# A change to a kernel

A Trainium2 kernel in raw Bass. Each change is traced through the code before it is run; then its result is given, and at the end why.

## The inputs

From the reference program:

~~~python
D_MODEL = 1024
BATCH = 1
SEQ = 1024
DEPTH = 1
D_MIX = D_MODEL
RWKV_HEAD = 64
RWKV_HEADS = 8
RWKV_WIDTH = RWKV_HEADS * RWKV_HEAD
DECAY_LORA = 64
ICLR_LORA = 64
GATE_LORA = 128
MLA_HEADS = 8
MLA_NOPE = 64
MLA_ROPE = 32
MLA_V = 64
MLA_WIDTH = MLA_HEADS * MLA_V
Q_LORA = 384
KV_LORA = 256
ROPE_BASE = 10000.0
ATTN_BLOCK = 128
D_FF = 4 * D_MODEL
ALPHA = (2 * DEPTH) ** 0.25
BETA = (8 * DEPTH) ** -0.25
LN_EPS = 1e-5
RMS_EPS = 1e-6
GN_EPS = 64e-5
RWKV_SPLITS = [RWKV_WIDTH, RWKV_WIDTH, RWKV_WIDTH, DECAY_LORA, ICLR_LORA, GATE_LORA]
MLA_SPLITS = [Q_LORA, KV_LORA, MLA_ROPE]
RWKV_COLS = sum(RWKV_SPLITS)
MLA_COLS = sum(MLA_SPLITS)
IN_COLS = RWKV_COLS + MLA_COLS
kernel_name = "hymba_rwkv7_mla_deepnorm_layer"
_drawn_inputs = setup_inputs
def setup_inputs(seed: int = 0) -> dict:
    key = jax.random.key(seed)
    ks = jax.random.split(key, 26)
    f32 = jnp.float32
    nrm = lambda k, shape, s: jax.random.normal(k, shape, f32) * s
    L = DEPTH
    x = jax.random.normal(ks[0], (BATCH, SEQ, D_MODEL), f32)
    offset = jax.random.randint(ks[1], (BATCH, 1), 0, 4096, dtype=jnp.int32)
    positions = (offset + jnp.arange(SEQ, dtype=jnp.int32)[None, :]).astype(jnp.int32)
    return {
        "x": x,
        "positions": positions,
        "w_in": nrm(ks[2], (L, D_MODEL, IN_COLS), D_MODEL ** -0.5),
        "shift_mu": jax.random.uniform(ks[3], (L, RWKV_COLS), f32),
        "decay_w0": jax.random.uniform(ks[4], (L, RWKV_WIDTH), f32, -5.0, 1.0),
        "decay_w2": nrm(ks[5], (L, DECAY_LORA, RWKV_WIDTH), 0.1),
        "iclr_a0": nrm(ks[6], (L, RWKV_WIDTH), 0.5),
        "iclr_a2": nrm(ks[7], (L, ICLR_LORA, RWKV_WIDTH), 0.1),
        "gate_g2": nrm(ks[8], (L, GATE_LORA, RWKV_WIDTH), GATE_LORA ** -0.5),
        "k_k": 0.85 + nrm(ks[9], (L, RWKV_WIDTH), 0.05),
        "k_a": 1.0 + nrm(ks[10], (L, RWKV_WIDTH), 0.05),
        "r_k": nrm(ks[11], (L, RWKV_HEADS, RWKV_HEAD), 0.1),
        "lnx_g": 1.0 + nrm(ks[12], (L, RWKV_WIDTH), 0.1),
        "lnx_b": nrm(ks[13], (L, RWKV_WIDTH), 0.01),
        "q_norm_g": 1.0 + nrm(ks[14], (L, Q_LORA), 0.1),
        "w_uq": nrm(ks[15], (L, Q_LORA, MLA_HEADS * (MLA_NOPE + MLA_ROPE)), Q_LORA ** -0.5),
        "kv_norm_g": 1.0 + nrm(ks[16], (L, KV_LORA), 0.1),
        "w_ukv": nrm(ks[17], (L, KV_LORA, MLA_HEADS * (MLA_NOPE + MLA_V)), KV_LORA ** -0.5),
        "w_out": nrm(ks[18], (L, D_MIX, D_MODEL), BETA * D_MIX ** -0.5),
        "ln1_g": 1.0 + nrm(ks[19], (L, D_MODEL), 0.1),
        "ln1_b": nrm(ks[20], (L, D_MODEL), 0.01),
        "w_ffn1": nrm(ks[21], (L, D_MODEL, D_FF), D_MODEL ** -0.5),
        "w_ffn2": nrm(ks[22], (L, D_FF, D_MODEL), BETA * D_FF ** -0.5),
        "ln2_g": 1.0 + nrm(ks[23], (L, D_MODEL), 0.1),
        "ln2_b": nrm(ks[24], (L, D_MODEL), 0.01),
    }
def setup_inputs(seed=0):
    import zlib
    import numpy as np
    out = dict(_drawn_inputs(seed))
    spreads = {}
    factors = {'decay_w2': 5.632,
     'k_k': 61.592,
     'k_a': 17.667,
     'lnx_g': 8.275,
     'lnx_b': 64.0,
     'q_norm_g': 8.0,
     'kv_norm_g': 7.917,
     'ln1_b': 5.671,
     'ln2_b': 5.711}
    for name, (base, spread) in spreads.items():
        noise = np.random.default_rng([zlib.crc32(name.encode()), seed]).standard_normal(out[name].shape)
        drawn = base * np.exp(spread * noise) if base else spread * noise
        out[name] = __import__('jax').numpy.asarray(drawn.astype(out[name].dtype))
    for name, factor in factors.items():
        out[name] = (out[name] * factor).astype(out[name].dtype)
    return out
~~~

## The kernel

This version passes the check below. Parts that the changes do not touch are left out, as marked.

~~~python
from contextlib import ExitStack
import numpy as np
import concourse.bass as bass
from concourse import mybir
ALU = mybir.AluOpType
ACT = mybir.ActivationFunctionType
F32 = mybir.dt.float32
F32R = mybir.dt.float32r
I32 = mybir.dt.int32
AX_X = mybir.AxisListType.X
P = 128
D = 1024
S = 1024
KT = D // P
TT = S // P
HALF = 512
# ... lines 17 to 20 left out
RT = RW // P
# ... lines 22 to 25 left out
DFF = 4096
ALPHA = 2.0 ** 0.25
LN_EPS, RMS_EPS, GN_EPS = 1e-5, 1e-6, 64e-5
CH = 64
NC_ = S // CH
# ... lines 31 to 71 left out
    def at(self, name, kb, shape, dtype=F32):
        return self.nc.alloc_sbuf_tensor_at(name, shape, dtype, offset=BASE + int(kb * KB))
def sems(nc, ctx, *names):
    return [ctx.enter_context(nc.semaphore(n)) for n in names]
# ... lines 76 to 113 left out
def input_projection(nc, mem, k, t, x, w_in, positions):
# ... lines 115 to 128 left out
    k.lat_hi = [mem.at(f"latent_hi{c}", kb, [P, S], F32R) for c, kb in enumerate((38, 42, 46, 50, 114))]
    k.lat_lo = [mem.at(f"latent_lo{c}", kb, [P, S], F32R) for c, kb in enumerate((94, 98, 102, 14, 18))]
# ... lines 131 to 137 stand in the diff
    root = [mem.at(f"latent_root{n}", 26 + 4 * n, [P, S]) for n in range(2)]
    turns = mem.at("turns", 34, [P, S])
    pos = mem.at("positions", 10, [P, S], I32)
    key_square = [mem.at(f"key_square{c}", kb, [P, S]) for c, kb in enumerate((82, 82, 106, 110))]
    rotating = [mem.at(f"slab{j}", 106 + 4 * j, [P, S]) for j in range(2)]
    w_lora = mem.at("w_lora", 70, [P, 2, RW])
    logw = mem.at("logw", 22, [P, NC_, CH])
# ... lines 145 to 159 left out
    SUM_BANK = (0, 0, 2, 2)
# ... lines 161 to 170 left out
    sums = lambda c: ps[:, SUM_BANK[c], 0:RT * TT * 2].rearrange("p (c t h) -> p c t h", c=RT, t=TT)
# ... lines 172 to 175 left out
    with ExitStack() as ctx:
# ... lines 177 to 657 left out
        def _(pool):
            G = nc.gpsimd
            def widen(c):
# ... lines 661 to 663 left out
                G.tensor_copy(out, src).then_inc(wide_done, 1)
            def blend(c):
                pool.wait_ge(key_rate, c + 1)
                pool.wait_ge(kk_done, c + 1)
                G.tensor_tensor(hT[:, T_K + c, :], hT[:, T_K + c, :], rate[:], ALU.mult).then_inc(blend_done, 1)
            def undecay_beta(c):
                pool.wait_ge(decayed, 2 * c + 2)
                pool.wait_ge(beta_done, c + 1)
                G.tensor_tensor(beta[c % 2][:], beta[c % 2][:], undecay[:], ALU.mult).then_inc(beta_ready, 1)
# ... lines 673 to 676 left out
def mla(nc, mem, k, t):
# ... lines 678 to 686 left out
    k_lo = [mem.at(f"k_lo{z}", 154 + 16 * z, [P, S], F32R) for z in range(SETS)]
# ... lines 688 to 696 stand in the diff
    k.first_tiles = [mem.at(n, 115 + j, [P, RT, CH]) for j, n in enumerate(("inverse_t_0", "inverse_0", "low_t_0"))]
    k.first_decay, k.first_undecay, k.first_kd, k.first_rd = (
        mem.at(n, 86 + j, [P, RT, CH]) for j, n in enumerate(("decay_0", "undecay_0", "k_undecayed_0", "r_decayed_0")))
# ... lines 700 to 706 stand in the diff
    rot_raw = mem.at("rot_raw", 6, [P, S])
# ... lines 708 to 720 left out
    dram = lambda name, shape: nc.dram_tensor(name, shape, F32, kind="Internal").ap()
    nope_d, rope_d, key_d = ([dram(f"{n}_d{j}", [NH * rows, S]) for j in range(2)]
                             for n, rows in (("nope", HD), ("rope", ROPE), ("kn", HD)))
    clear_parts = [rows[a:min(a + P, rows.shape[0]), :]
                   for rows in (x.rearrange("(a d) -> a d", d=HALF) for x in (k.inv_d, k.inv_t_d))
                   for a in range(0, rows.shape[0], P)]
    A, O = (0, 1), (6, 7)
    T = ((2, 3), (4, 5))
    PAIRS = ((4, 5), (6, 7), (2, 3))
    flat = lambda pair, rows=slice(0, P): ps[rows, pair[0]:pair[0] + 2, :].rearrange("p b n -> p (b n)")
# ... lines 731 to 736 stand in the diff
    LATE_TURNS = {0: ("late", None), 1: (None, 7), 2: (6, 5), 3: (4, 3), 4: (2, 1), 5: (0, None), 6: (None, "m")}
# ... lines 738 to 746 left out
    STAGED = (("key", 0), ("nope", 0), ("rope", 0), ("nope", 1), ("key", 1), LATE[1], ("rope", 1))\
        + tuple(LATE[h] for h in (2, 3, 4))
    STAGE = {name: (n % 2, n) for n, name in enumerate(STAGED)}
# ... lines 750 to 774 left out
    with ExitStack() as ctx:
        solve_in, solve_done, x_out, small_in, first_in = sems(
# ... lines 777 to 782 left out
        late_made, rot_out, turn_in, turned, rot_sum, staged_hi, staged_lo, values_taken = sems(
# ... lines 784 to 795 left out
        def _(sp):
# ... lines 797 to 799 left out
            def turn(i):
                sp.wait_ge(rot_out, i + 1)
                if i:
                    sp.wait_ge(rot_sum, i)
# ... lines 804 to 806 left out
            def stage_leaves(name):
                j, n = STAGE[name]
                sp.wait_ge(staged_hi, n + 1)
# ... lines 810 to 813 left out
            def load(h):
                z = h % SETS
                for name in (("nope", h // 2), ("key", h // 2), ("rope", h // 4)):
                    sp.wait_ge(stage_out[STAGE[name][0]], moved(name))
# ... lines 818 to 828 left out
            sp.wait_ge(zeroed, 1)
# ... lines 830 to 836 stand in the diff
                    stage_leaves(LATE[h + 1])
                if h == 0:
                    stage_leaves(("rope", 1))
                if h + SETS < NH:
                    load(h + SETS)
                if h == 4:
                    for j in range(2):
                        sp.wait_ge(stage_out[j], moved(STAGED[len(STAGED) - 2 + j]))
                    sp.wait_ge(late_made, len(LATE))
# ... lines 846 to 848 left out
                    for p in range(2):
                        own = slice(64 * p, 64 * p + 64)
                        sp.dma_start(k.own_merge[own, :, :], t["merge"][own, :, own]).then_inc(small_in, 16)
# ... lines 852 to 867 stand in the diff
# ... lines 868 to 872 left out
                if h == 2:
                    sp.wait_ge(zeros_out, 16 * len(clear_parts))
                    sp.wait_ge(late_made, len(LATE))
# ... lines 876 to 885 left out
        def _(pe):
            mm = nc.tensor.matmul
            def left(name):
# ... lines 889 to 893 left out
                else:
                    pe.wait_ge(staged_lo, STAGE[name][1] + 1)
# ... lines 896 to 1029 left out
        def _(act):
# ... lines 1031 to 1036 left out
            def stage_product(name):
# ... lines 1038 to 1041 left out
                A_(stage_hi[j][:], flat(PAIRS[pair]), ACT.Copy).then_inc(staged_hi, 1)
            def stage_late(h):
                j = stage_free(LATE[h])
                act.wait_ge(late_made, h)
                A_(stage_hi[j][:], flat(A), ACT.Copy).then_inc(staged_hi, 1)
            def stage_rope(i):
                j = stage_free(("rope", i))
                act.wait_ge(rot_sum, i + 1)
                A_(stage_hi[j][:], rope_a[:], ACT.Copy).then_inc(staged_hi, 1)
            def rotary_out(i):
# ... lines 1052 to 1054 left out
                if i:
                    act.wait_ge(turn_in, P * i)
                    act.wait_ge(rot_sum, i)
# ... lines 1058 to 1068 left out
            def sweep(h, more):
                late = h + 1 in LATE
                for kt in range(TT):
# ... lines 1072 to 1080 left out
                    if more and kt == (6 if late else 5):
# ... lines 1082 to 1088 stand in the diff
                    return
# ... lines 1090 to 1117 left out
        def _(dve):
# ... lines 1119 to 1189 left out
            def own_leaves():
                rows, tile = lo64, RT - 1
                dve.wait_ge(inverted, 4 * (NH - 1))
# ... lines 1193 to 1198 stand in the diff
                for b in range(2):
# ... lines 1200 to 1207 left out
        def _(pool):
            G = nc.gpsimd
            def head_leaves(h):
# ... lines 1211 to 1213 left out
                G.tensor_tensor(k.att_out[:], k.att_v[:], k.att_sum[:], ALU.mult).then_inc(y_ready, 1)
# ... lines 1215 to 1218 left out
                G.tensor_tensor(k.att_lo[:], k.att_out[:], k.att_hi[:].bitcast(F32), ALU.subtract).then_inc(y_split, 1)
            G.memset(zeros[:], 0.0).then_inc(zeroed, 1)
            pool.wait_ge(zeroed, 1)
            for z in range(SETS):
                G.memset(k_hi[z][ONE, :].bitcast(F32), 1.0)
                G.memset(k_lo[z][ONE, :].bitcast(F32), 0.0)
                last = G.memset(q_lo[z][ONE, :].bitcast(F32), 0.0)
            last.then_inc(consts_set, 1)
            pool.wait_ge(consts_set, 1)
            G.memset(v_all[:, :, :, 1, :].rearrange("p t i d -> p (t i) d"), 1.0).then_inc(ones_set, 1)
# ... lines 1229 to 1235 stand in the diff
                    step.wait()
                    rest = solve[:, :, 0:j, j + 1:SB]
                    step.mark(G.tensor_tensor(rest, rest, part, ALU.add))
                    step.wait()
# ... lines 1240 to 1253 stand in the diff
def spread_stats(nc, outs, wide, ident):
    for tt in range(TT):
# ... lines 1256 to 1262 stand in the diff
    k.later, k.w_out = t["gate_g2"], t["w_out"]
def rwkv_chunks(nc, mem, k):
    ident, ps = k.ident, k.ps
    hT, cum, kk_all, beta, mask, merge = k.hT, k.cum_all, k.kk_all, k.beta_all, k.mask, k.own_merge
    at = [118.0]
    def new(name, shape, dtype=F32, copies=1):
# ... lines 1269 to 1283 left out
    inv_t, inv, low_t = ([first] + new(name, tile, copies=2)
# ... lines 1285 to 1289 left out
    prod = new("product", tile)
    rhs = new("rhs", tile)
    state_sum = new("state_sum", tile)
# ... lines 1293 to 1311 stand in the diff
        base_in = sems(nc, ctx, "d_base_in0", "d_base_in1", "d_base_in2")
# ... lines 1313 to 1339 left out
        def _(pe):
            mm = nc.tensor.matmul
            def rhs_step(n):
# ... lines 1343 to 1354 left out
                                  start=False, stop=True)
# ... lines 1356 to 1362 stand in the diff
                                  start=True, stop=True)
# ... lines 1364 to 1389 left out
            def scores_step(m):
                q, a = m % 2, m % 3
                if m >= 1:
                    pe.wait_ge(kd_ready, m)
                    pe.wait_ge(rd_ready, m)
                    pe.wait_ge(sc_ready, m)
                for c in range(RT):
                    for p in range(2):
                        mm(ps[own[p], B_KS, cols(2 * c + A_)], kd[q][own[p], c, :], kk_all[own[p], c, now(m)],
                           start=True, stop=True)
                    for p in range(2):
                        mm(ps[own[p], B_KS, cols(2 * c + R)], kd[q][own[p], c, :], rd[a][own[p], c, :],
                           start=True, stop=True)
                    for p in range(2):
                        last = mm(ps[own[p], B_B, cols(c)], beta[own[p], c, now(m)], rd[a][own[p], c, :],
                                  start=True, stop=True)
                last.then_inc(scores_mm, 1)
            def transposes(m):
                q = m % 2
                if m >= 1:
                    pe.wait_ge(tok_ready, m)
                else:
                    pe.wait_ge(sums_left, 2)
                    pe.wait_ge(values_left, 2)
                for c in range(RT):
                    for p in range(2):
                        mm(ps[own[p], B_BKT, cols(B * RT + c)], beta[own[p], c, now(m)], k.eye[own[p], :],
                           start=True, stop=True)
                    for p in range(2):
                        mm(ps[own[p], B_BKT, cols(K * RT + c)], kd[q][own[p], c, :], k.eye[own[p], :],
                           start=True, stop=True)
                if m == 0:
                    pe.wait_ge(centred, 1)
                if m % 4 == 0:
                    pe.wait_ge(v_in[m // 4], 16)
                for c in range(RT):
                    for p in range(2):
                        last = mm(ps[own[p], B_V, cols(c)], hT[own[p], T_V + c, now(m)], centre[own[p], :],
                                  start=True, stop=True)
                last.then_inc(tr_done, 1)
            def product(bank, lhsT, rhs_of, at=0):
                for c in range(RT):
                    for p in range(2):
                        last = mm(ps[own[p], bank, cols(at + c)], lhsT[own[p], c, :], rhs_of[own[p], c, :],
                                  start=True, stop=True)
                return last
            def stage(m, chain, ahead):
                n, z = m - 1, m % 3
                if ahead and m:
                    pe.wait_ge(base_in[z], 96 * (m // 3 + (z > 0)))
# ... lines 1440 to 1467 stand in the diff
            for m in range(NC_ + 1):
                stage(m, m > 0, m < NC_)
        @block.scalar
        def _(act):
# ... lines 1472 to 1478 left out
            def product_out(n):
                act.wait_ge(t1_mm, n + 1)
                if n >= 1:
                    act.wait_ge(xt_mm, n)
                A(prod[:], view(B_T1), ACT.Copy).then_inc(t1_out, 1)
            def u_step(n):
# ... lines 1485 to 1487 left out
                A(u[:], view(B_SA), ACT.Copy).then_inc(sa_ready, 1)
            def y_leave(n):
                act.wait_ge(y_mm, n + 1)
                A(y_all[:, :, now(n)], view(B_RY, at=Y0), ACT.Copy).then_inc(y_out, 1)
            def tokens_step(m):
                act.wait_ge(tr_done, m + 1)
                if m >= 2:
                    act.wait_ge(y_mm, m - 1)
                A(v_tok[m % 2][:], view(B_V), ACT.Copy).then_inc(v_ready, 1)
                A(bk_tok[m % 2][:].rearrange("p a c n -> p (a c) n"), view(B_BKT, 2 * RT), ACT.Copy)\
                    .then_inc(tok_ready, 1)
            A(k.att_sum[own[0], :], ps[own[0], B_BKT, :], ACT.Copy).then_inc(sums_left, 1)
            A(k.att_v[own[0], :], ps[own[1], B_BKT, :], ACT.Copy).then_inc(values_left, 1)
            product_out(0)
# ... lines 1502 to 1518 stand in the diff
# ... lines 1519 to 1525 left out
            def rhs_out(n):
# ... lines 1527 to 1529 left out
                V.tensor_copy(rhs[:], view(B_RY)).then_inc(rhs_ready, 1)
            def state_out(n):
                dve.wait_ge(s_mm, n + 1)
                step.mark(V.tensor_tensor(state_sum[:], state[n % 2][:], view(B_SA), ALU.add))
                step.wait()
                if n >= 1:
                    dve.wait_ge(y_mm, n)
# ... lines 1537 to 1545 stand in the diff
                if m >= 2:
                    dve.wait_ge(y_mm, m - 1)
                both = mask[:].rearrange("p (o n) -> p o n", o=1).to_broadcast([P, RT, P])
                until = mask[:, CH:P].rearrange("p (o n) -> p o n", o=1).to_broadcast([P, RT, CH])
                V.tensor_tensor(ks[q][:].rearrange("p c a t -> p c (a t)"),
                                ps[:, B_KS, :].rearrange("p (c n) -> p c n", n=P), both, ALU.mult)
                V.tensor_tensor(bs[q][:], view(B_B), until, ALU.mult).then_inc(sc_ready, 1)
# ... lines 1553 to 1575 left out
            mask_step(0)
# ... lines 1577 to 1594 stand in the diff
                    invert_sums(m - 1)
# ... lines 1596 to 1598 left out
        def _(pool):
            G = nc.gpsimd
# ... lines 1601 to 1616 left out
def mix_ffn(nc, mem, k, t, out):
    ps, x1, ident = k.ps, k.x1, k.ident
    HK = KT // 2
    NU = DFF // (2 * P)
    NP = NU // 2
    LO, HI = slice(0, HALF), slice(HALF, S)
    dram = lambda name, shape: nc.dram_tensor(name, shape, F32, kind="Internal").ap()
    HIDDEN = ("h11", "h21", "h22", "s1", "s2", "s3", "s4")
    hid_d = {n: dram(f"hid_{n}", [P, NU, HALF]) for n in HIDDEN}
# ... lines 1626 to 1666 left out
    def quarters(kb, i, first=0):
# ... lines 1668 to 1673 left out
    def pieces(tag, *spec):
        made, where = [], {}
        for i, (names, raw, hi, lo) in enumerate(spec):
            shape = [P, len(names), HALF]
            if raw is None:
                raw = mem.at(f"w{tag}_{i}_raw", lo, shape)[:]
            made.append((raw, mem.at(f"w{tag}_{i}_hi", hi, shape, F32R), mem.at(f"w{tag}_{i}_lo", lo, shape, F32R)))
            where.update({n: (i, j) for j, n in enumerate(names)})
        return made, where
    A12_, S12_, S34_ = ("a11", "a12"), ("s1", "s2"), ("s3", "s4")
    first_set = pieces("0", (A12_, quarters(190, 0), 198, 190), (("a21", "a22"), quarters(190, 1), 202, 194))
    second_set = pieces("1", (A12_, quarters(46, 0), 42, 46), (("a21", "a22"), quarters(46, 1), 38, 50))
# ... lines 1686 to 1692 stand in the diff
    wset = lambda u: (first_set, second_set, third_set)[u] if u < 3 else (even_set, odd_set)[u % 2]
# ... lines 1694 to 1712 left out
    S_NAMES = ("s1", "s2", "s3", "s4")
    def hidden(u, name):
        if u < PLAIN and name[0] == "h":
            return first_relu[RELU[u, name]]
        return hid[("h11", "h12", "h21", "h22")[S_NAMES.index(name)]] if u == 0 else hid[name]
# ... lines 1718 to 1720 left out
    STAGE = ((190, 194, 198, 202), (174, 178, 182, 70), (6, 10, 14, 18), (22, 26, 30, 34), (38, 42, 46, 50), (74, 78, 82, 86))
# ... lines 1722 to 1737 left out
    A_OF = ("h11", "s1", "s2", "s3", "h22", "s4", "h21")
# ... lines 1739 to 1749 left out
    with ExitStack() as ctx:
# ... lines 1751 to 1760 left out
        w1_in, hi_w, lo_w, sums_w, prod, copied, sums_c, hid_done, sums_h = sems(
# ... lines 1762 to 1767 stand in the diff
            "g_copied", "g_read", "g_based", "g_added")
# ... lines 1769 to 1778 left out
        def _(sp):
# ... lines 1780 to 1789 left out
            sp.dma_start(gain1[:], t["ln"][0:1, :].to_broadcast([P, D])).then_inc(rows_in, 16)
            sp.dma_start(bias1[:], t["ln"][1:2, :].to_broadcast([P, D])).then_inc(rows_in, 16)
            def load1(u):
                if u == 2:
                    sp.dma_start(third[:, 0:2, :, :].rearrange("p c k m -> p (c k) m"), t["w_ffn1"][u]).then_inc(w1_in, 16)
                    sp.dma_start(third[:, 2, :, :], t["w_ffn1"][u + NU][:, 0:HK, :]).then_inc(w1_in, 16)
                    sp.dma_start(third_a22[:], t["w_ffn1"][u + NU][:, HK:KT, :]).then_inc(w1_in, 16)
                    return
                for i in range(2):
                    sp.dma_start(landing(u)[:, i, :, :], t["w_ffn1"][u + NU * i]).then_inc(w1_in, 16)
            def spill(u, *which):
                for name, done, count in which:
                    sp.wait_ge(done, 4 * u + count)
                    sp.dma_start(hid_d[name][:, u, :], hidden(u, name)[:]).then_inc(spilled[name], 16)
            SUMS = (("s1", sums_h, 1), ("s3", sums_h, 2), ("s2", sums_h, 3), ("s4", sums_h, 4))
            def load2(q):
                i, p = divmod(q, NP)
# ... lines 1807 to 1813 stand in the diff
# ... lines 1814 to 1837 left out
            sp.wait_ge(hi_w, split_base(2) + 1)
# ... lines 1839 to 1845 stand in the diff
                    sp.wait_ge(lo_w, split_base(u + 1) + 2)
                    sp.wait_ge(sums_w, 4 * u)
                    load1(u + 2)
                if u == NU - 1:
                    sp.wait_ge(prod, 7 * (NU - 1 - PLAIN))
                    sp.wait_ge(lo_w, split_base(NU))
                    sp.wait_ge(sums_w, 4 * (NU - PLAIN))
                    load2(0)
                    load2(1)
                    sp.wait_ge(prod, prods(u, "p5"))
# ... lines 1856 to 1858 left out
                if u == NU - 1:
                    sp.wait_ge(prod, prods(u, "p2"))
                    load2(3)
                spill(u, ("h21", hid_done, 4))
            spill(NU - 1, *SUMS)
            sp.wait_ge(prod, 7 * (NU - PLAIN))
# ... lines 1865 to 1871 stand in the diff
                        sp.dma_start(slot[:, p, :, :], t["w_ffn2"][p][:, :, LO]).then_inc(slot_in, 16)
# ... lines 1873 to 1875 left out
                if q == 20:
                    sp.wait_ge(hid_done, 4 * NU)
                    sp.dma_start(gain2[:], t["ln"][2:3, :].to_broadcast([P, D])).then_inc(rows2_in, 16)
                    sp.dma_start(bias2[:], t["ln"][3:4, :].to_broadcast([P, D])).then_inc(rows2_in, 16)
# ... lines 1880 to 2100 left out
        def _(act):
# ... lines 2102 to 2228 left out
            for u in range(PLAIN, NU):
                nxt = u + 1
                if nxt < NU:
                    act.wait_ge(w1_in, landed_by(nxt))
                    if nxt > 3:
                        act.wait_ge(prod, 7 * (nxt - 3))
                    w_high(nxt, 0)
                if u > PLAIN:
                    act.wait_ge(sums_c, 7 * (u - 3) + 6)
                act.wait_ge(prod, prods(u, "p1"))
                A(p1_sb[:], ps[:, bank_of(u, "p1"), :], COPY).then_inc(copied, 1)
# ... lines 2240 to 2245 stand in the diff
                    for q in range(4):
# ... lines 2247 to 2266 left out
        def _(dve):
# ... lines 2268 to 2388 left out
            def low_t(n, kt):
# ... lines 2390 to 2415 left out
            def added(u, name, dst, part):
                dve.wait_ge(prod, prods(u, name))
# ... lines 2418 to 2429 left out
            for u in range(PLAIN, NU):
                nxt = u + 1
                if nxt < NU:
                    w_low(nxt, 0)
# ... lines 2434 to 2441 stand in the diff
                if nxt < NU:
                    w_low(nxt, 2)
                settle(u, 1)
                added(u, "p7", u3_sb[:], u2_sb[:])
                if nxt < NU:
                    w_low(nxt, 3)
                settle(u, 2)
                dve.wait_ge(sums_h, 4 * u)
                dve.wait_ge(spilled["h22"], 16 * u)
# ... lines 2451 to 2461 left out
                dve.wait_ge(spilled["h11"], 16 * u)
# ... lines 2463 to 2468 left out
                dve.wait_ge(spilled["h21"], 16 * u)
# ... lines 2470 to 2544 left out
        def _(pool):
            G = nc.gpsimd
            step = k.pool_steps.on(pool)
            def sums(u):
                a11, a12, a21, a22 = (block_of(u, n) for n in ("a11", "a12", "a21", "a22"))
                s1, s2, s3, s4 = (raw_of(u, n) for n in ("s1", "s2", "s3", "s4"))
                if u == 2:
# ... lines 2552 to 2559 stand in the diff
                G.tensor_tensor(s1, a21, a22, ALU.add).then_inc(sums_w, 1)
                pool.wait_ge(sums_w, 4 * (u - 2) + 1)
                G.tensor_tensor(s3, a11, a21, ALU.subtract).then_inc(sums_w, 1)
                pool.wait_ge(sums_w, 4 * (u - 2) + 2)
                G.tensor_tensor(s2, s1, a11, ALU.subtract).then_inc(sums_w, 1)
                pool.wait_ge(sums_w, 4 * (u - 2) + 3)
                G.tensor_tensor(s4, a12, s2, ALU.subtract).then_inc(sums_w, 1)
            pool.wait_ge(rows_in, 32)
            for tt in range(TT - 1):
# ... lines 2569 to 2571 left out
                G.tensor_tensor(x1[:, tt, :], x1[:, tt, :], bias1[:], ALU.add).then_inc(normed, 1)
            pool.wait_ge(xlow_lo, KT)
            for kt in range(HK):
# ... lines 2575 to 2577 left out
                G.tensor_tensor(b12_raw[:, kt, :], b12_raw[:, kt, :], b11, ALU.subtract).then_inc(t1_made, 1)
                pool.wait_ge(t1_made, kt + 1)
                G.tensor_tensor(b11, t3_raw[:, kt, :], b11, ALU.add).then_inc(t2_made, 1)
            for kt in range(HK):
                pool.wait_ge(t2_made, kt + 1)
                G.tensor_tensor(xt_raw[:, HK + kt, :], xt_raw[:, HK + kt, :], xt_raw[:, kt, :], ALU.subtract).then_inc(t4_made, 1)
            def hidden_sums(u):
                h11, h12, h21, h22, s1, s2, s3, s4 = (hidden(u, n)[:] for n in ("h11", "h12", "h21", "h22") + S_NAMES)
# ... lines 2586 to 2590 left out
                for name, ready, a, b, dst, op in (("s1", 2, h12, h22, s1, ALU.add), ("s3", 3, h11, h12, s3, ALU.subtract),
# ... lines 2592 to 2606 stand in the diff
            hidden_sums(NU - 1)
            def combine(q):
# ... lines 2609 to 2618 left out
                G.tensor_tensor(dst, a, b, ALU.subtract).then_inc(combined, 1)
            def add(i):
                first, kept, ready = {3: (4, (p5_all,), (based, 0)), 5: (0, (u2_all, p5_all), (read2, 6))}[i]
                for h in range(2):
                    pool.wait_ge(ready[0], ready[1] + h + 1)
                    at = xo[:, first + 2 * h:first + 2 * h + 2, HI]
                    for part in kept:
                        if part is p5_all and len(kept) > 1:
                            pool.wait_ge(added2, 3 + 2 * h)
                        G.tensor_tensor(at, at, part[:, 2 * h:2 * h + 2, :], ALU.add).then_inc(added2, 1)
# ... lines 2629 to 2636 left out
    mem = Memory(nc)
# ... lines 2638 to 2656 left out
    k.merge = mem.at("merge", 153, [P, 12, P], I32)
# ... lines 2658 to 2682 left out
def lay_out(i):
# ... lines 2684 to 2706 left out
    merge = [(same & (rc // b % 2 == 1) & (cc // b == rc // b - 1)) for b in (1, 2, 4, 8, 16, 32)]
    merge = np.stack([m for mm in merge for m in (mm, mm.T)], axis=1).astype(np.int32)
# ... lines 2709 to 2732 left out
~~~

## The check

Each version is built for the chip and then run in the instruction-level simulator with its race detector on. The run must end, and the outputs must be finite and agree with the reference within bounds. A version can fail by a data race, a semaphore race, a deadlock, NaN or inf, wrong values, a read of memory that it has not written, or a refusal by the build. The simulator fills memory that was never written with NaN and refuses most reads of bytes that still belong to an earlier tile. The race detector takes semaphore waits and drains, with what follows from them, as order. Queue order serves between TensorE's matmuls and transposes, except in the row-tile case below; on another engine it does not order a compute instruction's write after an earlier compute instruction's read, whatever the distance. It also counts as data races, when nothing orders them, two engines on one PSUM bank and 32-partition quadrant, reads included; two matmuls from different row tiles of one tiling mode into one bank and quadrant; and two Pool instructions in which different Q7 cores both read or both write the same 16 partitions, the cores being counted from each operand's start partition. A wait on an engine's compute instruction covers its earlier compute instructions. Most reads of SBUF or PSUM bytes last written under another tensor's name are refused, padding included.

## Change 1, to the kernel above

~~~diff
--- before.py
+++ after.py
@@ -131,7 +131,7 @@
     dram = lambda name, shape: nc.dram_tensor(name, shape, F32, kind="Internal").ap()
     k.r_d, k.key_d, k.v_d, k.cum_d, k.kk_d, k.beta_d = (
         dram(n, [P, RT, S]) for n in ("r_d", "key_d", "v_d", "cum_d", "kk_d", "beta_d"))
-    k.low_d, k.inv_d, k.inv_t_d = (dram(n, [RT * P * SB * (CH + 1)]) for n in ("low_d", "inv_d", "inv_t_d"))
+    k.low_d, k.inv_d, k.inv_t_d = (dram(n, [NB * P * SB * (CH + 1)]) for n in ("low_d", "inv_d", "inv_t_d"))
     k.trig_d = dram("trig_d", [2, P, S])
     ones, trig, key_rot, norm = k.ones, k.trig_in, k.key_rot, k.key_norm
     square = mem.at("latent_square", 14, [P, QLT, S])
@@ -688,9 +688,9 @@
     probs = [mem.at(f"probs{n}", 70 + 4 * n, [P, S]) for n in range(3)]
     w_nope = up_weights(mem, "w_nope", 106, 197, [P, QLT, NH, HD])
     w_val = k.w_val
-    solve = mem.at("solve", 82, [P, RT, SB, SB])
-    solved = mem.at("solved", 86, [P, RT, SB, SB])
-    outer = mem.at("outer", 190, [P, RT, 64])
+    solve = mem.at("solve", 82, [P, NB, SB, SB])
+    solved = [mem.at(f"solved{c}", kb, [P, SB, SB]) for c, kb in enumerate((18, 34))]
+    outer = mem.at("outer", 30, [P, NB, 256])
     k.own_merge = mem.at("own_merge", 111, [P, 12, CH], I32)
     k.eye = mem.at("eye", 114, [P, CH])
     k.mask = mem.at("mask", 114.25, [P, P])
@@ -700,7 +700,7 @@
     k.kk_all = mem.at("kk_all", 94, [P, RT, S])
     k.beta_all = mem.at("beta_all", 142, [P, RT, S])
     k.cum_all = mem.at("cum_all", 174, [P, RT, S])
-    blocks = lambda x, c: x.rearrange("(c n e) -> c n e", c=RT, n=P)[c][:, 0:SB * CH]\
+    blocks = lambda x, c: x.rearrange("(c n e) -> c n e", c=NB, n=P)[c][:, 0:SB * CH]\
         .rearrange("n (i j) -> n i j", j=CH)[:, :, 0:SB]
     cos4, sin4 = mem.at("cos4", 191, [P, S]), mem.at("sin4", 203, [P, S])
     rope_a, rope_b = mem.at("rope_a", 22, [P, S]), mem.at("rope_b", 30, [P, S])
@@ -731,6 +731,7 @@
     lo64, hi64, pe32, sw32 = slice(0, 64), slice(64, 128), slice(64, 96), slice(96, 128)
     ONE = slice(96, 97)
     halves = [slice(b * HALF, (b + 1) * HALF) for b in range(2)]
+    SOLVE_FROM = (SB - 2, 20, 15, 10, 0)
     S_ORDER = list(range(TT - 1, -1, -1))
     LATE = {1: ("nope", 2), 2: ("key", 2), 3: ("nope", 3), 4: ("key", 3)}
     TURNS = {0: (7, 6), 1: (5, 4), 2: (3, 2), 3: (1, 0), 4: (None, "m")}
@@ -830,7 +831,7 @@
             for part in clear_parts:
                 sp.dma_start(part, zeros[0:part.shape[0], :]).then_inc(zeros_out, 16)
             sp.wait_ge(values_taken, RT)
-            for c in range(RT):
+            for c in range(NB):
                 sp.dma_start(solve[:, c, :, :], blocks(k.low_d, c)).then_inc(solve_in, 16)
             for h in range(NH - 1):
                 if h + 1 in LATE:
@@ -852,16 +853,16 @@
                         sp.dma_start(k.eye[own, :], t["ident"][own, own]).then_inc(small_in, 16)
                     sp.dma_start(k.mask[:], t["chunk_mask"]).then_inc(small_in, 16)
                 if h == 5:
-                    sp.wait_ge(solve_done, 2)
-                    for c in range(RT):
+                    sp.wait_ge(solve_done, 1 + NB)
+                    for c in range(NB):
                         sp.dma_start(blocks(k.inv_t_d, c), solve[:, c, :, :]).then_inc(x_out, 16)
-                        sp.dma_start(blocks(k.inv_d, c), solved[:, c, :, :]).then_inc(x_out, 16)
+                        sp.dma_start(blocks(k.inv_d, c), solved[c][:]).then_inc(x_out, 16)
                 if h >= 5:
                     sp.wait_ge(st_ready, TT * (h + 1))
                     dst, src = ((k.cum_all, k.cum_d), (k.beta_all, k.beta_d))[h - 5]
                     sp.dma_start(dst[:], src).then_inc(reloaded, 16)
                 if h == 6:
-                    sp.wait_ge(x_out, 32 * RT)
+                    sp.wait_ge(x_out, 32 * NB)
                     for x, dst in zip((k.inv_t_d, k.inv_d, k.low_d), k.first_tiles):
                         for p in range(2):
                             own = slice(64 * p, 64 * p + 64)
@@ -1082,7 +1083,7 @@
                         row(h + 1)
                     if not more and kt == 5:
                         act.wait_ge(reloaded, 16 * 5)
-                        act.wait_ge(x_out, 32 * RT)
+                        act.wait_ge(x_out, 32 * NB)
                         A_(k.first_decay[:], k.cum_all[:, :, 0:CH], ACT.Exp, scale=-EXP_M05)
                         A_(k.first_undecay[:], k.cum_all[:, :, 0:CH], ACT.Exp, scale=EXP_M05).then_inc(first_exps, 1)
                 if not more:
@@ -1193,6 +1194,7 @@
                 dve.wait_ge(y_split, 2 * (NH - 2))
                 step.mark(V.tensor_tensor(k.att_out[:], k.att_v[:], k.att_sum[:], ALU.mult))
                 dve.wait_ge(zeros_out, 16 * len(clear_parts))
+                dve.wait_ge(x_out, 32 * NB)
                 step.wait()
                 step.mark(V.tensor_copy(own_hi[:], k.att_out[:]))
                 step.wait()
@@ -1229,7 +1231,7 @@
             step = k.pool_steps.on(pool)
             def solve_steps(js):
                 for j in js:
-                    shape = [P, RT, j, SB - 1 - j]
+                    shape = [P, NB, j, SB - 1 - j]
                     part = outer[:, :, 0:j * (SB - 1 - j)].rearrange("p c (a b) -> p c a b", a=j)
                     step.mark(G.tensor_tensor(part, solve[:, :, 0:j, j:j + 1].to_broadcast(shape),
                                               solve[:, :, j:j + 1, j + 1:SB].to_broadcast(shape), ALU.mult))
@@ -1240,14 +1242,18 @@
             for h in range(NH - 2):
                 head_leaves(h)
                 if h == 0:
-                    pool.wait_ge(solve_in, 16 * RT)
+                    pool.wait_ge(solve_in, 16 * NB)
+                    pool.wait_ge(rot_sum, 2)
+                    pool.wait_ge(staged_hi, STAGE[("rope", 1)][1] + 1)
                 if h < 4:
-                    solve_steps(range(SB - 2 - 4 * h, max(SB - 6 - 4 * h, 0), -1))
+                    solve_steps(range(SOLVE_FROM[h], SOLVE_FROM[h + 1], -1))
                 if h == 4:
                     G.memset(solve[:].rearrange("p c a b -> p c (a b)")[:, :, 0:SB * SB:SB + 1], 1.0)\
                         .then_inc(solve_done, 1)
                     pool.wait_ge(solve_done, 1)
-                    G.tensor_copy(solved[:], solve[:].rearrange("p c a b -> p c b a")).then_inc(solve_done, 1)
+                    pool.wait_ge(late_made, len(LATE))
+                    for c in range(NB):
+                        G.tensor_copy(solved[c][:], solve[:, c, :, :].rearrange("p a b -> p b a")).then_inc(solve_done, 1)
 def widened(stats, wide, c):
     src = stats[:, c, :, :].rearrange("p t h -> p (t h)").rearrange("p (a o) -> p a o", o=1)
     return wide[:].rearrange("p (a d) -> p a d", d=HD), src.to_broadcast([P, 2 * TT, HD])
@@ -1256,7 +1262,8 @@
         at = tt % 4 * P
         last = nc.tensor.matmul(outs[tt // 4][:, at:at + P], wide[:, tt * P:(tt + 1) * P], ident[:], start=True, stop=True)
     return last
-SB = 16
+SB = 32
+NB = RT * 16 // SB
 def matrices(x):
     return x.rearrange("(c m p r j) -> c m p r j", c=RT, m=NC_, p=2, j=CH)[:, :, :, 0:CH, :]
 def rwkv_inputs(nc, mem, k, t):
@@ -1293,19 +1300,18 @@
     assert at[0] <= 174, at
     k.y_all = y_all = mem.at("y_all", 94, [P, RT, S])
     centre = mem.at("centre", 114.75, [P, CH])
-    FIRST, LEVELS = 4, 2
+    LEVEL = 5
     own = (slice(0, 64), slice(64, P))
     B, K, A_, R = 0, 1, 0, 1
     B_SA, B_RY, B_T1, B_X, B_KS, B_B, B_BKT, B_V = range(8)
-    Y0, XT0 = RT, RT
+    Y0 = RT
     cols = lambda c: slice(c * CH, (c + 1) * CH)
     view = lambda bank, n=RT, at=0: ps[:, bank, at * CH:(at + n) * CH].rearrange("p (c n) -> p c n", n=CH)
     now = lambda m: slice(m * CH, (m + 1) * CH)
     with ExitStack() as ctx:
         exps, kd_ready, rd_ready, scores_mm, tr_done, sc_ready, tok_ready = sems(
             nc, ctx, "d_exps", "d_kd_ready", "d_rd_ready", "d_scores_mm", "d_tr_done", "d_sc_ready", "d_tok_ready")
-        t1_mm, t1_out, xt_mm, x_up, xt_up = sems(
-            nc, ctx, "d_t1_mm", "d_t1_out", "d_xt_mm", "d_x_up", "d_xt_up")
+        t1_mm, t1_out, xt_mm, xt_up = sems(nc, ctx, "d_t1_mm", "d_t1_out", "d_xt_mm", "d_xt_up")
         rhs_mm, rhs_ready, sa_mm, sa_ready, s_mm, state_ready, y_mm, y_out, v_ready = sems(
             nc, ctx, "d_rhs_mm", "d_rhs_ready", "d_sa_mm", "d_sa_ready", "d_s_mm", "d_state_ready", "d_y_mm",
             "d_y_out", "d_v_ready")
@@ -1356,7 +1362,7 @@
                 last.then_inc(rhs_mm, 1)
             def sa_step(n):
                 pe.wait_ge(rhs_ready, n + 1)
-                pe.wait_ge(xt_up, LEVELS * (n + 1))
+                pe.wait_ge(xt_up, n + 1)
                 for c in range(RT):
                     for p in range(2):
                         last = mm(ps[own[p], B_SA, cols(c)], inv_t[n % 3][own[p], c, :], rhs[own[p], c, :],
@@ -1440,28 +1446,20 @@
                     product(B_T1, low_t[z], inv[z]).then_inc(t1_mm, 1)
                 if chain:
                     rhs_step(n)
-                if ahead:
-                    pe.wait_ge(t1_out, LEVELS * m + 1)
-                    if m >= 1:
-                        pe.wait_ge(xt_up, LEVELS * m)
-                    product(B_X, inv_t[z], prod)
-                    product(B_X, prod, inv_t[z], XT0).then_inc(xt_mm, 1)
+                if ahead and m:
+                    scores_step(m)
                 if chain:
                     sa_step(n)
                 if ahead:
-                    pe.wait_ge(x_up, m + 1)
-                    product(B_T1, low_t[z], inv[z]).then_inc(t1_mm, 1)
+                    pe.wait_ge(t1_out, m + 1)
+                    if m >= 1:
+                        pe.wait_ge(xt_up, m)
+                    product(B_X, prod, inv_t[z]).then_inc(xt_mm, 1)
+                    if m:
+                        transposes(m)
                 if chain:
                     state_step(n)
-                if ahead:
-                    pe.wait_ge(t1_out, LEVELS * m + 2)
-                    pe.wait_ge(xt_up, LEVELS * m + 1)
-                    product(B_X, prod, inv_t[z], XT0).then_inc(xt_mm, 1)
-                if chain:
                     y_step(n)
-                if ahead and m:
-                    scores_step(m)
-                    transposes(m)
             product(B_T1, low_t[0], inv[0]).then_inc(t1_mm, 1)
             scores_step(0)
             transposes(0)
@@ -1502,17 +1500,15 @@
             tokens_step(0)
             for m in range(NC_ + 1):
                 if 0 < m < NC_:
-                    product_out(LEVELS * m)
+                    product_out(m)
                 if m < NC_ - 1:
                     exp_step(m + 1)
                 if m:
                     u_step(m - 1)
-                if m < NC_:
-                    product_out(LEVELS * m + 1)
+                if 0 < m < NC_:
+                    tokens_step(m)
                 if m:
                     y_leave(m - 1)
-                if 0 < m < NC_:
-                    tokens_step(m)
         @block.vector
         def _(dve):
             V = nc.vector
@@ -1537,9 +1533,9 @@
                 V.tensor_tensor(state[1 - n % 2][:], state_sum[:],
                                 decay[n % 3][:, :, CH - 1:CH].to_broadcast([P, RT, CH]), ALU.mult)\
                     .then_inc(state_ready, 1)
-            def merged(x, l, transposed):
-                m01 = merge[:, 2 * l + transposed:2 * l + transposed + 1, :].to_broadcast([P, RT, CH])
-                return V.copy_predicated(x[:], m01, view(B_X, at=transposed * XT0))
+            def merged(x):
+                m01 = merge[:, 2 * LEVEL + 1:2 * LEVEL + 2, :].to_broadcast([P, RT, CH])
+                return V.copy_predicated(x[:], m01, view(B_X))
             def mask_step(m):
                 q = m % 2
                 dve.wait_ge(scores_mm, m + 1)
@@ -1577,18 +1573,13 @@
             for m in range(NC_ + 1):
                 if m:
                     rhs_out(m - 1)
+                if 0 < m < NC_:
+                    mask_step(m)
                 if m < NC_:
-                    dve.wait_ge(xt_mm, LEVELS * m + 1)
-                    merged(inv[m % 3], FIRST, 0).then_inc(x_up, 1)
-                    merged(inv_t[m % 3], FIRST, 1).then_inc(xt_up, 1)
+                    dve.wait_ge(xt_mm, m + 1)
+                    merged(inv_t[m % 3]).then_inc(xt_up, 1)
                 if m:
                     state_out(m - 1)
-                if m < NC_:
-                    dve.wait_ge(xt_mm, LEVELS * m + 2)
-                    dve.wait_ge(xt_up, LEVELS * m + 1)
-                    merged(inv_t[m % 3], FIRST + 1, 1).then_inc(xt_up, 1)
-                if 0 < m < NC_:
-                    mask_step(m)
                 if m < NC_ - 1:
                     r_step(m + 1)
                 if 1 <= m < 5:
@@ -1686,7 +1677,7 @@
     even_set = pieces("e", (A12_, quarters(70, 0), 190, 194), (("a22",), quarters(70, 1, 1), 182, 184),
                       (S12_, None, 198, 202), (S34_, None, 174, 178))
     odd_set = pieces("o", (A12_, quarters(70, 0), 42, 38), (("a22",), quarters(70, 1, 1), 62, 64),
-                     (S12_, None, 46, 54), (S34_, None, 50, 58))
+                     (S12_, None, 54, 46), (S34_, None, 58, 50))
     third_set = pieces("2", (A12_, third[:, 0:2, :, :].rearrange("p c k m -> p c (k m)"), 190, 194),
                        (("a22",), third_a22[:].rearrange("p (c k) m -> p c (k m)", c=1), 182, 184),
                        (S12_, None, 198, 202), (S34_, None, 174, 178))
@@ -1762,6 +1753,8 @@
             nc, ctx, "f_w1_in", "f_hi_w", "f_lo_w", "f_sums_w", "f_prod", "f_copied", "f_sums_c",
             "f_hid_done", "f_sums_h")
         spilled = {n: sems(nc, ctx, f"f_spilled_{n}")[0] for n in HIDDEN}
+        first_sums_out, = sems(nc, ctx, "f_first_sums_out")
+        left_by = lambda name, u: 16 * (u - (name in S_NAMES))
         stage_in = sems(nc, ctx, *(f"g_stage_in{r}" for r in range(RING)))
         slot_in, x_back, rows2_in, combined, hi2, lo2, step_mm, out_mm, copied2, read2, based, added2 = sems(
             nc, ctx, "g_slot_in", "g_x_back", "g_rows_in", "g_combined", "g_hi", "g_lo", "g_step_mm", "g_out_mm",
@@ -1807,7 +1800,8 @@
                 r = q % RING
                 if q >= RING:
                     sp.wait_ge(step_mm, q - RING + 1)
-                sp.wait_ge(spilled[A_OF[i]], 16 * (2 * p + 2))
+                sp.wait_ge(first_sums_out, 64)
+                sp.wait_ge(spilled[A_OF[i]], left_by(A_OF[i], 2 * p + 2))
                 sp.dma_start(stage[r]["a_raw"][:], hid_d[A_OF[i]][:, 2 * p:2 * p + 2, :]).then_inc(stage_in[r], 16)
                 rows, cols = B_OF[i]
                 src = t["w_ffn2"][rows * NP + p][:, :, (LO, HI)[cols]]
@@ -1839,7 +1833,9 @@
             load1(3)
             HIDS = (("h22", hid_done, 1), ("h11", hid_done, 3), ("h21", hid_done, 4))
             spill(0, *HIDS)
-            spill(0, *SUMS)
+            for n, name in enumerate(("s1", "s3", "s2", "s4")):
+                sp.wait_ge(sums_h, n + 1)
+                sp.dma_start(hid_d[name][:, 0, :], hidden(0, name)[:]).then_inc(first_sums_out, 16)
             spill(1, *HIDS)
             for u in range(PLAIN, NU):
                 if u < NU - 2:
@@ -1865,7 +1861,7 @@
             for q in range(4, STEPS):
                 if q == 5:
                     for n in HIDDEN:
-                        sp.wait_ge(spilled[n], 16 * NU)
+                        sp.wait_ge(spilled[n], left_by(n, NU))
                 load2(q)
                 if q == 5:
                     for p in range(2):
@@ -2240,6 +2236,10 @@
                 if nxt < NU:
                     w_high(nxt, 1)
                     act.wait_ge(sums_w, 4 * (nxt - 1))
+                    if nxt == 3:
+                        act.wait_ge(sums_h, 8)
+                        for name in ("h11", "h21", "h22"):
+                            act.wait_ge(spilled[name], 32)
                     w_high(nxt, 2)
                     w_high(nxt, 3)
                 else:
@@ -2434,8 +2434,7 @@
                     w_low(nxt, 1)
                 if u == PLAIN:
                     dve.wait_ge(sums_w, 4)
-                    for name in S_NAMES:
-                        dve.wait_ge(spilled[name], 16)
+                    dve.wait_ge(first_sums_out, 64)
                 settle(u, 0)
                 dve.wait_ge(copied, u - 1)
                 added(u, "p6", u2_sb[:], p1_sb[:])
@@ -2552,8 +2551,6 @@
                     pool.wait_ge(first_mm, 6)
                 elif u == 3:
                     pool.wait_ge(first_mm, 8)
-                    for name in ("h11", "h21", "h22"):
-                        pool.wait_ge(spilled[name], 32)
                 else:
                     pool.wait_ge(prod, 7 * (u - 3))
                 pool.wait_ge(w1_in, landed_by(u))
@@ -2592,15 +2589,16 @@
                                                    ("s2", 3, s1, h11, s2, ALU.subtract), ("s4", 4, h21, s2, s4, ALU.subtract)):
                     pool.wait_ge(hid_done, 4 * u + ready)
                     if u >= PLAIN:
-                        pool.wait_ge(spilled[name], 16 * u)
+                        pool.wait_ge(spilled[name], left_by(name, u))
                     if name in ("s2", "s4"):
                         pool.wait_ge(sums_h, 4 * u + (2 if name == "s2" else 3))
                     G.tensor_tensor(dst, a, b, op).then_inc(sums_h, 1)
             sums(2)
             hidden_sums(0)
+            sums(3)
             hidden_sums(1)
             for u in range(PLAIN, NU):
-                if u < NU - 1:
+                if 3 <= u < NU - 1:
                     sums(u + 1)
                 if u > PLAIN:
                     hidden_sums(u - 1)
~~~

### Trace

1. Hunks in order.
 - `low_d/inv_d/inv_t_d` sized by NB and SB.
 - `solve` becomes [P,NB,SB,SB] at 82; `solved` becomes two tiles at 18 and 34; `outer` moves from 190 to 30.
 - `blocks` uses NB; `SOLVE_FROM` is new; solve loads, x_out stores and their counts use NB.
 - DVE `own_leaves` gains an x_out wait; Pool gains rot_sum, staged_hi and late_made waits.
 - SB is 32 and NB = 4*16//32 = 2.
 - Chunk phase: one merge level (LEVEL 5), `x_up` and XT0 gone, PE/ACT/DVE orders changed.
 - FFN: `odd_set` swaps hi and lo of the sums; `first_sums_out` and `left_by` are new; ACT gains waits at nxt == 3, Pool loses them; `sums(3)` precedes `hidden_sums(1)`.

2. DRAM shape. Before: 4·128·16·65 = 532480 elements; after: 2·128·32·65 = 532480. `matrices` gives 128 matrices of 65·64 = 4160. `blocks` gives rows of 2080 = 32·65, so the second block of a matrix starts at row 32, column 32. The slice 0:2048, viewed 32×64 and cut to 32 columns, is the diagonal block. `clear_parts` keeps its shape. Closed.

3. Solve loop. `SOLVE_FROM = (30,20,15,10,0)` gives j = 30..21, 20..16, 15..11, 10..1: every j once, descending. The largest `part` is 15·16 = 240 ≤ 256. The diagonal memset 0:1024:33 touches 32 elements. `step.wait()` stands between each product and its add and after the add, so reuse of `outer` is ordered. Right.

4. Counts. solve_in is 2·16 = 32 against `16 * NB`. solve_done is 1 from the memset plus 2 from the copies, against `1 + NB`. x_out is 4 stores, 64, against `32 * NB`. Agreed.

5. Bytes of solve. It is 2·1024·4 = 8 KiB, 82 to 90, exactly the old solve plus solved. Its upper half is now written early, after `values_taken, RT`, instead of at h == 4. Who held 86..90 then? `k.w_val`'s place is left out. The later holders `first_decay` and so on come after `act.wait_ge(x_out, 32 * NB)`, which covers both stores. The early half rests on unprinted lines.

6. Bytes of outer and solved. `outer` is 2 KiB at 30..32, inside `rope_b` (30..34). Could a rope sum still read it? `pool.wait_ge(rot_sum, 2)` precedes the first product and there are two rope sets, so that closes. `solved0` at 18..22 lies on `latent_lo4`, which the late products read; `pool.wait_ge(late_made, len(LATE))` comes after the fourth. `solved1` at 34..38 was `turns`; its holder in mla is not printed. `own_hi` gains `dve.wait_ge(x_out, 32 * NB)`, fitting an overlap of a write after it in `own_leaves` with one of these tiles.
 Can the new Pool waits hang? staged_hi 7 is rope 1, which SP's `if h == 0: stage_leaves(("rope", 1))` places in head 0's trip. Pool has finished `head_leaves(0)` by then. late_made 4 belongs to LATE heads 1 to 4, and Pool waits for it only at h == 4. SP needs solve_done only at h == 5. No cycle is visible.

7. Merge level in the chunk phase. The mask list is (mm, mm.T) for b = 1..32, so index 2·5+1 = 11 is the transposed b = 32 mask, which the old second level used. PE writes `product(B_X, prod, inv_t[z])` at column 0 and `merged` reads `view(B_X)` at 0. `inv` is only read now: it holds 32-blocks with cleared corners, as T1 needs. The operation and operand kinds of `copy_predicated` are unchanged.

8. Semaphores of that level. m=0: T1(0), `product_out(0)` gives t1_out 1, X(0) gives xt_mm 1, `merged` gives xt_up 1. m=1: T1(1) gives t1_mm 2; `product_out(1)` waits t1_mm 2 and xt_mm 1; `sa_step(0)` waits xt_up 1; X(1) waits t1_out 2 and xt_up 1, so DVE's read of B_X is over. m=15 ends with t1_out, xt_mm and xt_up at 16, and `sa_step(15)` waits 16. T1(m) overwrites B_T1 after the previous stage waited t1_out m. Closed.

9. Deadlock over the new order. PE stage m: T1, rhs(m-1), scores(m), sa(m-1), X(m), transposes(m), state, y. DVE: rhs_out(m-1), mask(m) (scores_mm m+1, y_mm m-1), merged(m), state_out(m-1). ACT: product_out(m), exp, u(m-1), tokens(m), y_leave(m-1). At m=7: scores(7) needs rd_ready 7 from r_step(7) at the end of DVE's trip 6, and sc_ready 7 from mask(6), also in trip 6. mask(7) needs y_mm 6, which stage 6 gives. tokens(7) needs tr_done 8, given before state(6). At m=16 only the chain half remains. No cycle in the printed waits.

10. Buffers under the new order. mask(m) writes ks and bs of parity m; y(m-2) was their last reader and y_mm m-1 covers it. tokens(m) overwrites the tokens of m-2 after the same count. transposes(m) overwrites B_BKT and B_V after tok_ready m, whose copy follows the v copy on ACT; a wait covers earlier instructions. r_step(m+1) follows `state_out(m-1)`, which waits y_mm m-1.

11. One order is removed. Formerly ACT's y_leave(m-1) stood before tokens(m), so a wait on v_ready m+1 also covered the read of B_RY. Now it does not. Does rhs_step(m), which writes B_RY next, wait y_out m? Its wait lines are left out; `y_out` exists and is incremented by y_leave. The Trainium skill's PSUM page says a matmul and a reader on one bank and quadrant collide, so an explicit y_out wait is needed. This stays open, without printed evidence of a fault.

12. FFN odd set. Each sums tile is 4 KiB. Raw and lo move to 46..54, hi to 54..62. `sums(3)` writes 46..54, held by `second_set`'s lo; `pool.wait_ge(first_mm, 8)` precedes it, the same event that formerly reached ACT's writes there through sums_w. ACT's hi write at 54..62 takes over the removed Pool waits: `act.wait_ge(sums_h, 8)` and spilled 32 for h11, h21, h22. The first covers Pool's reads for u = 0 and 1, h12 included; the second covers the DMA reads. Later, u=5: raw waits prod 14, units 2 and 3 finished, and ACT's hi waits `7 * (nxt - 3)` = 14. Closed.

13. Does `sums(3)` before `hidden_sums(1)` hang? It needs first_mm 8 and load1(3). SP issues load1(3) after `hi_w, split_base(2) + 1`, before any spill. ACT then waits sums_h 8, and hidden_sums(1) needs hid_done up to 8 from the plain units. The loop's `3 <= u` skips a second sums(3). SP's load1(4) wait, sums_w 8, is met. Closed.

14. Spill counts. u=0's four sums now add to first_sums_out: 64, waited in full, so no partial count is read. For S names, units 1..u-1 give 16(u-1), which is `left_by`; h names keep 16u. At NU = 16 the s names reach 240 and `left_by(n, NU)` is 240. DVE's first settle waits first_sums_out 64; SP issues those stores once sums_h reaches 4, from `hidden_sums(0)`, ahead of `sums(3)`. Closed.

15. Weighing. No printed line gives a fault. The riskiest accesses are PE's write of B_RY after the ACT reorder (step 11) and the new tiles at 34 and 86 (steps 5, 6), whose closing lines are partly unseen. The riskiest new access that closes on print is ACT's hi write at 54..62, by `act.wait_ge(sums_h, 8)` with the spilled waits. The forecast is a pass; a data race is the likeliest failure otherwise.

Verdict before the run: it passes the check (chance of passing: 66 in 100).

### Result

The version passed the check. It also gave the right result on a Trainium2 chip.

## Why change 1 passed

A near version produced NaN or inf:

~~~text
NonfiniteError: low_d has 65536 nan elements, 50%
~~~

From that version to this one (the hunks that bear on the fault; 7 others are left out):

~~~diff
--- before.py
+++ after.py
@@ -132,5 +132,5 @@
     k.r_d, k.key_d, k.v_d, k.cum_d, k.kk_d, k.beta_d = (
         dram(n, [P, RT, S]) for n in ("r_d", "key_d", "v_d", "cum_d", "kk_d", "beta_d"))
-    k.low_d, k.inv_d, k.inv_t_d = (dram(n, [RT * P * SB * (CH + 1)]) for n in ("low_d", "inv_d", "inv_t_d"))
+    k.low_d, k.inv_d, k.inv_t_d = (dram(n, [NB * P * SB * (CH + 1)]) for n in ("low_d", "inv_d", "inv_t_d"))
     k.trig_d = dram("trig_d", [2, P, S])
     ones, trig, key_rot, norm = k.ones, k.trig_in, k.key_rot, k.key_norm
~~~

The place most easily broken is the DRAM layout shared by `matrices` and `blocks` when `SB` goes from 16 to 32. `NB = RT * 16 // SB` gives 2, so sizing by `NB` keeps 2·128·32·65 = 532480 elements. `matrices` then finds r = 65 rows of 64, a pitch of 4160. `blocks` has row pitch 2080 = 32·64 + 32, so consecutive rows start at (0,0) and (32,32) of each matrix: the two diagonal blocks, both inside the 64 written rows.

The near version kept `RT * P * SB * (CH + 1)`: 4·128·32·65 = 1064960. `matrices` then infers r = 130, a pitch of 8320, still writing only rows 0 to 63. `blocks` gets row pitch 4160, so every odd row starts at matrix row 65, never written. Each load of `solve[:, c, :, :]` reads 128·32·32 = 131072 elements, of which 64·1024 = 65536 are unwritten: the message's 65536 nan in `low_d`, 50%.

The deciding rule comes from the code's index arithmetic and the check's NaN filling of unwritten memory. The seven other hunks between the two versions are not printed; the size line alone accounts for the message, and what those hunks prevent is not shown.

The trace in hindsight. The forecast was right. Step 2 decided it: 532480 elements, 4160 per matrix, and 2080 placing the second block at row 32, column 32, all recount. It closed the size as printed without saying what an `RT` factor would do. The count totals hold: `part` at most 240, `x_out` 64, staged 7, `left_by` 240 at 16 units. Steps 5, 6 and 11 rested on left-out lines: the place of `k.w_val`, the holder of 34..38, `own_hi`, and the waits in `rhs_step`. The passing run, race detector included, reported no conflict at those places in the simulator, and the chip gave the right result; the old holders of those bytes and the waits in `rhs_step` stay unprinted.

To carry over. When a block size inside a DRAM buffer's size expression changes, recompute every inferred dimension in the writer's and the reader's `rearrange`, and check that each reader row starts in rows the writer fills.
